# A change to a kernel

A Trainium2 kernel in Tile for eight cores. Each change is traced through the code before it is run; then its result is given, and at the end why.

## The inputs

From the reference program:

~~~python
D_MODEL = 1024
BATCH = 1
SEQ = 256
DEPTH = 2
CHUNK = 64
Q_BLOCK = 128
D_FF = 2816
EPS = 1e-6
MLA_HEADS = 8
MLA_NOPE = 64
MLA_ROPE = 32
MLA_QK = MLA_NOPE + MLA_ROPE
MLA_V = 64
Q_LORA = 256
KV_LORA = 128
ROPE_BASE = 10000.0
RWKV_HEADS = 8
RWKV_HEAD = 64
RWKV_W = RWKV_HEADS * RWKV_HEAD
DECAY_LORA = 64
A_LORA = 64
GATE_LORA = 160
GN_EPS = 64e-5
MLA_W = MLA_HEADS * MLA_V
MIX_W = MLA_W + RWKV_W
MLA_IN = Q_LORA + KV_LORA + MLA_ROPE
RWKV_SIZES = (RWKV_W, DECAY_LORA, RWKV_W, RWKV_W, A_LORA, GATE_LORA)
RWKV_IN = sum(RWKV_SIZES)
N_IN = MLA_IN + RWKV_IN
kernel_name = 'hybrid_mla_rwkv7_macaron_encoder'
f32 = jnp.float32
_drawn_inputs = setup_float32
def setup_float32(seed: int = 0) -> dict:
    key = jax.random.key(0)
    ks = jax.random.split(key, 40)
    cnt = [0]
    L = DEPTH
    def nxt():
        kk = ks[cnt[0]]
        cnt[0] += 1
        return kk
    def nrm(shape, scale):
        return jax.random.normal(nxt(), shape, jnp.float32) * scale
    def gain(shape):
        return 1.0 + nrm(shape, 0.05)
    def unif(shape, lo, hi):
        return jax.random.uniform(nxt(), shape, jnp.float32, lo, hi)
    return {
        'x': nrm((BATCH, SEQ, D_MODEL), 1.0),
        'ffn1_norm': gain((L, D_MODEL)),
        'ffn1_w_gate': nrm((L, D_MODEL, D_FF), D_MODEL ** -0.5),
        'ffn1_w_up': nrm((L, D_MODEL, D_FF), D_MODEL ** -0.5),
        'ffn1_w_down': nrm((L, D_FF, D_MODEL), D_FF ** -0.5),
        'mix_norm': gain((L, D_MODEL)),
        'w_in': nrm((L, D_MODEL, N_IN), D_MODEL ** -0.5),
        'q_lat_norm': gain((L, Q_LORA)),
        'w_q_up': nrm((L, Q_LORA, MLA_HEADS * MLA_QK), Q_LORA ** -0.5),
        'kv_lat_norm': gain((L, KV_LORA)),
        'w_kv_up': nrm((L, KV_LORA, MLA_HEADS * (MLA_NOPE + MLA_V)), KV_LORA ** -0.5),
        'q_norm': gain((L, MLA_QK)),
        'k_norm': gain((L, MLA_QK)),
        'shift_mu': unif((L, RWKV_IN), 0.0, 1.0),
        'w0': unif((L, RWKV_W), -4.0, 0.0),
        'w2': nrm((L, DECAY_LORA, RWKV_W), 0.5 * DECAY_LORA ** -0.5),
        'a0': nrm((L, RWKV_W), 0.1),
        'a2': nrm((L, A_LORA, RWKV_W), A_LORA ** -0.5),
        'g2': nrm((L, GATE_LORA, RWKV_W), GATE_LORA ** -0.5),
        'k_k': 0.85 + nrm((L, RWKV_W), 0.05),
        'k_a': gain((L, RWKV_W)),
        'r_k': nrm((L, RWKV_HEADS, RWKV_HEAD), 0.1),
        'gn_gain': gain((L, RWKV_W)),
        'gn_bias': nrm((L, RWKV_W), 0.02),
        'out_norm_mla': gain((L, MLA_W)),
        'out_norm_rwkv': gain((L, RWKV_W)),
        'w_out': nrm((L, MIX_W, D_MODEL), MIX_W ** -0.5),
        'ffn2_norm': gain((L, D_MODEL)),
        'ffn2_w_gate': nrm((L, D_MODEL, D_FF), D_MODEL ** -0.5),
        'ffn2_w_up': nrm((L, D_MODEL, D_FF), D_MODEL ** -0.5),
        'ffn2_w_down': nrm((L, D_FF, D_MODEL), D_FF ** -0.5),
    }
def setup_float32(seed=0):
    import zlib
    import numpy as np
    out = dict(_drawn_inputs(seed))
    spreads = {}
    factors = {'k_k': 2.86, 'gn_bias': 3.239, 'ffn2_norm': 2.701}
    for name, (base, spread) in spreads.items():
        noise = np.random.default_rng([zlib.crc32(name.encode()), seed]).standard_normal(out[name].shape)
        drawn = base * np.exp(spread * noise) if base else spread * noise
        out[name] = __import__('jax').numpy.asarray(drawn.astype(out[name].dtype))
    for name, factor in factors.items():
        out[name] = (out[name] * factor).astype(out[name].dtype)
    return out
def setup_inputs():
    return {k: jnp.asarray(v).astype(jnp.bfloat16) for k, v in setup_float32(0).items()}
~~~

## The kernel

This version passes the check below. Parts that the changes do not touch are left out, as marked.

~~~python
import math
import ml_dtypes
import numpy as np
import concourse.bass as bass
from concourse import mybir
BF = mybir.dt.bfloat16
F32 = mybir.dt.float32
AF = mybir.ActivationFunctionType
OP = mybir.AluOpType
AX = mybir.AxisListType
ALL = ("core_a", "core_b", "hbm")
GROUPS = [list(range(8))]
L = 2
EPS = 1e-6
GN_EPS = 64e-5
KAPPA = 0.5 * math.exp(-0.5)
CENTER = 128 * KAPPA
LEVELS = (2, 4, 8, 16, 32, 64)
def input_shard_spec():
    last3 = (None, None, ALL)
    last2 = (None, ALL)
    spec = {n: last3 for n in (
        "ffn1_w_gate", "ffn1_w_up", "ffn1_w_down", "ffn2_w_gate", "ffn2_w_up", "ffn2_w_down",
        "w_q_up", "w_kv_up", "w2", "a2", "g2", "w_out")}
    spec.update({n: last2 for n in (
        "mix_norm", "ffn2_norm", "w0", "a0", "k_k", "k_a", "gn_gain", "gn_bias",
        "out_norm_mla", "out_norm_rwkv")})
    spec["r_k"] = (None, ALL, None)
    return spec
class Plan:
    HOP, DMA_IN, DMA_OUT = 0.16, 1.4, 0.8
    def __init__(self, tc):
        self.tc, self.slot = tc, {}
        self.free = {}
        self.wend, self.rend = {}, {}
        self.pipe = 0.0
        self.gap = 0.0
        self.last_load = 0.0
        self.mark, self.filler, self.tensor = None, None, tc.nc.tensor
        self.written = set()
    def queue(self, eng, key):
        plan = self
        class Queue:
            def __getattr__(self, name):
                fn = getattr(eng, name)
                def record(*a, **k):
                    return Op(plan, key, name, lambda: fn(*a, **k), list(a) + list(k.values()), k)
                return record
        return Queue()
    def send(self, cc, sem, dst, src):
        def fn():
            inc = cc.remote_dma_broadcast_einops(dst, src, remote_sem=sem, repeat="R p f -> S p R f")
            cc.wait_inc(sem, inc, acquire=[dst])
        return Op(self, "G", "send", fn, [dst, src], {})
    def key(self, ap):
        return self.slot.get(ap.name, ap.name)
    def begin(self, op):
        t = self.free.get(op.eng, 0.0)
        if any(n in self.slot and n not in self.written for n in op.names):
            return None
        for n in op.reads:
            if n in self.wend:
                e, k = self.wend[n]
                t = max(t, e + (op.near if k == op.eng else self.HOP))
        for n in op.writes:
            if n in self.wend:
                e, k = self.wend[n]
                if k != "dma" or op.kind != "dma_start":
                    t = max(t, e + (0.0 if k == op.eng else self.HOP))
            for k, e in self.rend.get(n, {}).items():
                t = max(t, e + (0.0 if k == op.eng else self.HOP))
        if op.paced:
            t = max(t, self.last_load + op.paced)
        return t
    def issue(self, op, t):
        if op.eng == "T" and op.warm is not None and self.filler is not None:
            t0 = self.free.get("T", 0.0)
            for n in op.writes:
                if n in self.wend:
                    t0 = max(t0, self.wend[n][0] + (0.0 if self.wend[n][1] == "T" else self.HOP))
                for k, e in self.rend.get(n, {}).items():
                    t0 = max(t0, e + (0.0 if k == "T" else self.HOP))
            o = op.warm
            cols = min(o.free_size(), 128)
            c = max(cols * 0.000513, 0.033)
            for _ in range(int((t - 0.1 - t0) * 0.9 / c)):
                self.tensor.matmul(o[:, 0:cols], lhsT=self.filler[:, 0:o.shape[0]], rhs=self.filler[:, 0:cols], start=True, stop=True)
        ins = op.fn()
        self.written.update(op.outs)
        end = t + op.cost
        self.free[op.eng] = end
        if op.kind == "dma_start":
            if op.paced:
                self.last_load = t
                if self.mark is not None:
                    self.tc.add_manual_dep(ins.ins, self.mark, mybir.DependencyInfo(
                        mybir.DependencyClass.Sync, mybir.DependencyReason.DATA), reason="pace")
            s = max(end + self.DMA_IN, self.pipe)
            self.pipe = s + op.move
            end = self.pipe + self.DMA_OUT
        elif op.kind == "send":
            s = max(end + 0.4, self.pipe)
            self.pipe = s + op.move
            end = self.pipe + 0.4
        elif op.eng == "V":
            self.mark = ins.ins.name
        k = op.eng if op.kind not in ("dma_start", "send") else "dma"
        for n in op.reads:
            r = self.rend.setdefault(n, {})
            r[k] = max(r.get(k, 0.0), end)
        for n in op.writes:
            self.wend[n] = (end, k)
        return ins
    def run(self, gens):
        class Thread:
            pass
        threads = []
        def add(gen, parent):
            th = Thread()
            th.gen, th.parent, th.kids, th.head, th.cond = gen, parent, 0, None, None
            th.lazy = parent.lazy if parent is not None else 0.0
            threads.append(th)
            return th
        def advance(th):
            while True:
                try:
                    v = next(th.gen)
                except StopIteration:
                    threads.remove(th)
                    if th.parent is not None:
                        th.parent.kids -= 1
                        if th.parent.kids == 0:
                            advance(th.parent)
                    return
                if isinstance(v, Op):
                    v.paced = self.gap if v.eng == "D" and getattr(th, "paces", False) else 0.0
                    th.head = v
                    return
                if v[0] == "pace":
                    self.gap, th.paces = v[1], True
                elif v[0] == "lazy":
                    th.lazy = v[1]
                elif v[0] == "until":
                    if not v[1]():
                        th.cond = v[1]
                        return
                elif v[0] == "spawn":
                    th.kids = len(v[1])
                    for k in [add(g, th) for g in v[1]]:
                        advance(k)
                    return
        for th in [add(g, None) for g in gens]:
            advance(th)
        while threads:
            for th in list(threads):
                if th.cond is not None and th.cond():
                    th.cond = None
                    advance(th)
            best, bt, bk = None, None, None
            for th in threads:
                if th.head is not None:
                    t = self.begin(th.head)
                    if t is not None and (bk is None or t + th.lazy < bk - 1e-9):
                        best, bt, bk = th, t, t + th.lazy
            assert best is not None, "threads wait for each other"
            op, best.head = best.head, None
            self.issue(op, bt)
            advance(best)
class Op:
    def __init__(self, plan, eng, kind, fn, args, kw):
        self.eng, self.kind, self.fn, self.paced = eng, kind, fn, 0.0
        aps = [a[:] if not hasattr(a, "space") and hasattr(a, "tensor") else a for a in args if hasattr(a, "rearrange")]
        outs = [kw["out"]] if "out" in kw else aps[:1]
        if "accum_out" in kw:
            outs.append(kw["accum_out"])
        ins = [a for a in aps if all(a is not o for o in outs)]
        self.writes = [plan.key(a) for a in outs]
        self.reads = [plan.key(a) for a in ins]
        self.names = [a.name for a in ins]
        self.outs = [a.name for a in outs]
        self.warm = None
        if kind == "matmul" and kw["start"] and len(outs[0].shape) == 2 and outs[0].shape[1] >= 64 and outs[0].dtype == F32:
            self.warm = outs[0]
        self.near = {"V": 0.06, "S": 0.06, "G": 0.08}.get(eng, 0.0)
        self.move = 0.0
        o = outs[0]
        n = o.free_size()
        if kind == "dma_start":
            self.cost = {"D": 0.39, "G": 0.6}.get(eng, 0.1)
            runs = o.ap[-1][1] * (4 if o.dtype == F32 else 2)
            self.move = max(o.nbytes() / 345e3 * (2.0 if runs < 512 else 1.0), 0.0 if runs > 8 else 0.1)
        elif kind == "send":
            self.cost = 0.05
            self.move = o.nbytes() / 360e3
        elif eng == "T":
            f32 = ins[0].dtype == F32
            self.cost = max(n * 0.000513, 0.033) * (3.3 if f32 else 1.0)
        elif eng == "G":
            self.cost = 0.35 + 0.16 * n if OP.pow in args else 0.06 + n * 0.0025
        else:
            n = max([n] + [a.free_size() for a in ins[:1]])
            spaces = [str(a.space) for a in [o] + ins]
            ps = any("PSUM" in s for s in spaces)
            if eng == "S":
                self.cost = (0.06 if ps else 0.1) + n / 1200 + (0.09 if "accum_out" in kw else 0.0)
            else:
                rate = 0.96
                if not ps and all(a.dtype == BF for a in [o] + ins[:1]):
                    if kind in ("tensor_scalar", "tensor_copy"):
                        rate *= 4
                    elif kind == "tensor_tensor":
                        rate *= 2
                self.cost = 0.06 + n / rate / 1000
                if kind == "tensor_tensor_scan":
                    self.cost += n / 960
def _tables():
    i = np.arange(128)
    row, col = i[:, None], i[None, :]
    ident = (row == col).astype(np.float32)
    strict_up = (row < col).astype(np.float32)
    incl_up = (row <= col).astype(np.float32)
    mask4 = np.concatenate([strict_up, incl_up, strict_up, incl_up], axis=1)
    def off(s):
        return ((row // (2 * s) == col // (2 * s)) & ((row // s) % 2 == 1) & ((col // s) % 2 == 0)).astype(np.float32)
    m1 = off(1)
    lev = np.concatenate([off(s).T for s in LEVELS], axis=1)
    bf = np.concatenate([ident, mask4, m1, m1.T, lev], axis=1)
    pos = np.arange(256, dtype=np.float32)
    inv = (np.float32(10000.0) ** (-np.arange(0, 32, 2, dtype=np.float32) / np.float32(32))).astype(np.float32)
    ang = (pos[:, None] * inv[None, :]).astype(np.float32)
    c, s = np.cos(ang), np.sin(ang)
    cs = np.concatenate([c, c, -s, s], axis=1).reshape(2, 128, 64).transpose(1, 0, 2)
    attn = np.zeros((1, 256), np.float32)
    attn[0, :64] = 1.0
    attn[0, 192:] = -1e9
    return bf, np.ascontiguousarray(cs), attn, ident
def kernel(tc, ins, outs):
    nc = tc.nc
    plan = Plan(tc)
    V, S, G, T, D = (plan.queue(e, k) for e, k in (
# ... lines 241 to 243 left out
    NB = bf_np.shape[1]
# ... lines 245 to 251 left out
    with es:
# ... lines 253 to 257 left out
        def sb(shape, dt, name, pool=None, tag=None):
            t = (pool or wk).tile(shape, dt, name=name, tag=tag or name)
            plan.slot[t[:].name] = tag or name
            return t
        def bank(h, i, dt=F32):
            n = f"q{h}{i}"
            t = ps.tile([128, 512 if dt == F32 else 1024], dt, name=n, tag=n)
            plan.slot[t[:].name] = n
            return t
        flags = set()
        tab = sb([128, NB], BF, "tab", cst)
        id32t = sb([128, 128], F32, "id32", cst)
# ... lines 270 to 281 left out
        NP = 40
# ... lines 283 to 293 left out
        def consts():
            yield G.memset(pb[:], 0.0)
            yield G.memset(mhalf[:], -0.5)
            yield V.memset(ones[:], 1.0)
            plan.filler = ones
            yield V.memset(ones32[:], 1.0)
            yield V.memset(twos[:], 2.0)
            yield V.memset(onev[:, 0:1], 1.0 / 256)
            yield V.memset(onev[:, 1:2], 1.0 / 128)
            yield V.memset(cen[:, 0:1], CENTER)
            yield V.memset(cen[:, 1:2], -CENTER)
        lp = "l p -> p l"
        mu = ins["shift_mu"]
        def params():
            def col(c, n, src, p0=0, p1=128, eng=None):
                return (eng or D).dma_start(out=pb[p0:p1, c:c + n], in_=src)
            yield col(GM, 2, ins["mix_norm"].rearrange(lp))
            yield col(MU, 2, mu[:, 512:576].rearrange(lp), 0, 64)
# ... lines 312 to 322 left out
        def params_sync():
            def col(c, n, src, p0=0, p1=128):
                return D.dma_start(out=pb[p0:p1, c:c + n], in_=src)
            yield col(G1, 2, ins["ffn1_norm"][:, bass.ds(pid * 128, 128)].rearrange(lp))
            yield col(MU, 2, mu[:, bass.ds(pid * 64 + 1088, 64)].rearrange(lp), 64, 128)
            yield col(MU + 4, 2, mu[:, bass.ds(pid * 64, 64)].rearrange(lp), 0, 64)
            yield col(MU + 4, 2, mu[:, bass.ds(pid * 64 + 576, 64)].rearrange(lp), 64, 128)
        def derive():
            yield G.tensor_copy(pf[:, 0:NP], pb[:, 0:NP])
            yield G.tensor_scalar(pf[:, W0:W0 + 4], pf[:, W0:W0 + 4], 0.5, None, OP.mult)
            yield G.tensor_scalar(pf[:, KA:KA + 2], pf[:, KA:KA + 2], 0.5, None, OP.mult)
            yield G.tensor_scalar(pf[:, KA1:KA1 + 2], pf[:, KA:KA + 2], -1.0, 1.0, OP.mult, OP.add)
            for l in range(L):
                yield G.tensor_copy(mub[l][:], pb[:, MU:MU + 8].rearrange("p (t l) -> p t l", l=L)[:, :, l:l + 1].to_broadcast([128, 4, 128]))
            yield G.tensor_scalar(rows[:, :, 0:96], rows[:, :, 0:96], 96 ** -0.5, None, OP.mult)
        def load_rows():
            for n, a, w in (("q_norm", 0, 96), ("k_norm", 96, 96), ("gn_gain", 192, 64), ("gn_bias", 256, 64)):
                yield D.dma_start(out=rows[:, :, a:a + w],
                                  in_=ins[n].rearrange("(o l) w -> o l w", o=1).to_broadcast([128, L, w]))
            yield D.dma_start(out=csb[:], in_=t_cs[:, :, :])
            yield D.dma_start(out=atm[:], in_=t_at[:, :])
            yield D.dma_start(out=tab[:, 128:NB], in_=t_bf[:, 128:NB])
        W = {}
# ... lines 346 to 353 left out
        def load_gu(l, f):
            wg, wu, wd, wd2 = W[l, f]
            g = ins[f"ffn{f}_w_gate"][l].rearrange("(k p) c -> p k c", p=128)
            u = ins[f"ffn{f}_w_up"][l].rearrange("(k p) c -> p k c", p=128)
            for a in range(4):
                yield D.dma_start(out=wg[a][:], in_=g[:, 2 * a:2 * a + 2, :])
                yield D.dma_start(out=wu[a][:], in_=u[:, 2 * a:2 * a + 2, :])
        def load_dn(l, f):
            wg, wu, wd, wd2 = W[l, f]
            dn = ins[f"ffn{f}_w_down"][l].rearrange("(r c) d -> r c d", r=8)
            for a in (0, 4):
                yield D.dma_start(out=wd[:, a:a + 4].rearrange("p r e d -> p r (e d)"),
                                  in_=dn[a:a + 4, 0:256, :].rearrange("r (p e) d -> p r (e d)", e=2))
            for a in (0, 4):
                yield D.dma_start(out=wd2[:, a:a + 4], in_=dn[a:a + 4, 256:352, :].rearrange("r p d -> p r d"))
# ... lines 369 to 378 left out
            for a in (0, 2, 4, 6):
                yield D.dma_start(out=win[:, a:a + 2, 512:928], in_=src[:, a:a + 2, 0:416])
            yield D.dma_start(out=lor[0:64, 0:64], in_=ins["w2"][l])
            yield D.dma_start(out=lor[0:64, 64:128], in_=ins["a2"][l])
            yield D.dma_start(out=lor[0:64, 128:192], in_=ins["g2"][l][0:64, :])
            yield D.dma_start(out=lor[0:96, 192:256], in_=ins["g2"][l][64:160, :])
            yield D.dma_start(out=wq[:], in_=ins["w_q_up"][l].rearrange("(t p) c -> p t c", p=128))
            yield D.dma_start(out=wkv[:], in_=ins["w_kv_up"][l])
            for h in range(2):
                yield D.dma_start(out=wo[64 * h:64 * h + 64],
                                  in_=ins["w_out"][l][512 * h:512 * h + 512, :].rearrange("(r p) d -> p r d", p=64))
        xbuf, sbuf_, ybuf, abuf = {}, {}, {}, {}
        shared = []
        for h in range(2):
            for i in range(3):
                xbuf[h, i] = xbuf[h, i + 3] = sb([128, 8, 128], BF, f"xr{h}{i}", rp)
                sbuf_[h, i] = sbuf_[h, i + 3] = sb([128, 8, 1], F32, f"sr{h}{i}", rp)
                shared += [xbuf[h, i][:], sbuf_[h, i][:]]
            xbuf[h, 6] = xbuf[h, 0]
            ybuf[h, 0] = ybuf[h, 1] = sb([128, 8, 66], F32, f"yr{h}", rp)
            shared.append(ybuf[h, 0][:])
            for j in range(3):
                abuf[h, j] = sb([128 if j < 2 else 96, 8, 128], BF, f"ar{h}{j}", rp)
                shared.append(abuf[h, j][:])
        NSEM = 2 * (11 + L + 3 * 2 * L)
        cc = es.enter_context(tc.collective(replica_groups=GROUPS, shared_outs=shared, sems=NSEM))
        sems = iter(cc.sems)
        def gather(dst, src):
            yield plan.send(cc, next(sems), dst, src)
        def bfv(ap):
            return ap.bitcast(BF)
        ss0 = [sb([128, 1], F32, f"ss0{h}", cst) for h in range(2)]
        x32 = [sb([128, 128], F32, f"x32{h}", tag=f"cum{h}") for h in range(2)]
        xT = [sb([128, 128], F32, f"xT{h}", cst) for h in range(2)]
        xt_tok = [sb([128, 128], F32, f"xtok{h}", cst) for h in range(2)]
        state = {}
        def par(*gens):
            yield ("spawn", gens)
        def until(d, k):
            yield ("until", lambda: k in d)
        def send_x(h, i, gcol):
            xs = sb([128, 128], BF, f"xs{h}")
            yield V.tensor_scalar(xs[:], xT[h][:], pf[:, gcol:gcol + 1], None, OP.mult)
            sq = sb([128, 128], BF, f"xsq{h}")
            yield S.activation(sq[:], xT[h][:], AF.Square)
            yield from gather(xbuf[h, i][:], xs[:])
            m = bank(h, 3)
            yield T.matmul(m[:, 0:1], lhsT=sq[:], rhs=ones[:, 0:1], start=True, stop=True)
            ss = sb([128, 1], F32, f"ss{h}")
            yield V.tensor_scalar(ss[:], m[:, 0:1], 1.0 / 1024, EPS / 8, OP.mult, OP.add)
            yield from gather(sbuf_[h, i][:], ss[:])
        def rstd_of(h, i, res, tl=None):
            red = sb([128, 1], F32, f"red{h}")
            if i == 0:
                yield V.tensor_scalar(red[:], ss0[h][:], 1.0 / 1024, EPS, OP.mult, OP.add)
            else:
                yield V.reduce_sum(red[:], sbuf_[h, i][:].rearrange("p r o -> p (r o)"), axis=AX.X)
            r = sb([128, 1], F32, f"rstd{h}")
            yield G.tensor_tensor(r[:], red[:], mhalf[:, 0:1], OP.pow)
            m = bank(h, 3)
            yield T.matmul(m[:, 0:128], lhsT=r[:].to_broadcast([128, 128]), rhs=id32, start=True, stop=True)
            rbc = sb([128, 128], F32, f"rbc{h}")
            yield S.copy(rbc[:], m[:, 0:128])
            res += [r, rbc]
            if tl is not None:
                tl["res"] = res
        def ffn(l, f, h, xi, final):
            wg, wu, wd, wd2 = W[l, f]
            xb = xbuf[h, xi] if xi else xb0[h]
            res, tl = [], {}
            pj = {}
            def gate():
                for j in range(3):
                    M = 128 if j < 2 else 96
                    p = bank(h, j)
                    for n, w in ((0, wg), (1, wu)):
                        for k in range(8):
                            if j < 2:
                                lhs = w[k // 2][:, k % 2, 0:256].rearrange("p (m e) -> p e m", e=2)[:, j, :]
                            else:
                                lhs = w[k // 2][:, k % 2, 256:352]
                            yield T.matmul(p[0:M, 128 * n:128 * n + 128], lhsT=lhs, rhs=xb[:, k, :], start=k == 0, stop=k == 7)
                    pj[j] = p
            def acts():
                yield from until(tl, "res")
                for j in range(3):
                    yield from until(pj, j)
                    yield from act(j, pj[j])
            def act(j, p):
                M = 128 if j < 2 else 96
                gu = sb([128, 2, 128], BF, f"gu{h}", tag=(f"LM{h}", f"pr2{h}")[j % 2])
                yield V.tensor_tensor(gu[0:M], p[0:M, 0:256].rearrange("p (a t) -> p a t", a=2),
                                res[1][0:M].unsqueeze(1).to_broadcast([M, 2, 128]), OP.mult)
                th = sb([128, 128], BF, f"th{h}", tag=f"th{h}{j % 2}")
                yield S.activation(th[0:M], gu[0:M, 0, :], AF.Tanh, scale=0.5)
                t2 = sb([128, 128], BF, f"t2{h}", tag=f"t2{h}{j % 2}")
                yield V.scalar_tensor_tensor(t2[0:M], th[0:M], 1.0, gu[0:M, 0, :], OP.add, OP.mult)
                snd = sb([M, 128], BF, f"as{h}{j}", tag=f"as{h}{j}")
                yield V.tensor_tensor(snd[:], t2[0:M], gu[0:M, 1, :], OP.mult)
                yield from gather(abuf[h, j][:], snd[:])
            yield from par(rstd_of(h, xi, res, tl), gate(), acts())
            yield from until(flags, ("d", l, f))
            p = bank(h, 3)
            for j in range(3):
                a = abuf[h, j]
                for rk in range(8):
                    w = wd[:, rk, j, :] if j < 2 else wd2[:, rk, :]
                    lhs, rhs = (a[:, rk, :], w) if final else (w, a[:, rk, :])
                    yield T.matmul(p[:, 0:128], lhsT=lhs, rhs=rhs, start=(j == 0 and rk == 0), stop=(j == 2 and rk == 7))
            if final:
                o = sb([128, 128], BF, f"os{h}")
                yield V.scalar_tensor_tensor(o[:], p[:, 0:128], 0.25, xt_tok[h][:], OP.mult, OP.add)
                yield from gather(xbuf[h, 6][:], o[:])
                yield D.dma_start(out=out[0, 128 * h:128 * h + 128, :].rearrange("t (r d) -> t r d", r=8), in_=xbuf[h, 6][:])
            else:
                yield V.scalar_tensor_tensor(xT[h][:], p[:, 0:128], 0.25, xT[h][:], OP.mult, OP.add)
        def mix(l, h, xi):
            win, lor, wq, wkv, wo = W[l, "m"]
            xb = xbuf[h, xi]
            res = []
            tl = {}
            def proj(p, c, c0, M=128):
                for k in range(8):
                    yield T.matmul(p[0:M, c:c + 128], lhsT=win[:, k, c0:c0 + M], rhs=xb[:, k, :], start=k == 0, stop=k == 7)
            def proj_ab():
                pA = bank(h, 0)
                yield from proj(pA, 0, 0)
                yield from proj(pA, 128, 288)
                tl["pA"] = pA
                pB = bank(h, 1)
                yield from proj(pB, 0, 128)
                yield from proj(pB, 128, 416)
                tl["pB"] = pB
                yield from proj_c()
            def proj_c():
                pC = bank(h, 2)
                yield from proj(pC, 0, 512)
                yield from proj(pC, 128, 640)
                yield from proj(pC, 256, 768)
                for k in range(8):
                    yield T.matmul(pC[:, 384:416], lhsT=xb[:, k, :], rhs=win[:, k, 896:928], start=k == 0, stop=k == 7)
                tl["pC"] = pC
            ym = sb([128, 128], BF, f"ym{h}")
            ysn = sb([128, 66], F32, f"ysn{h}")
            def rwkv():
                yield from until(tl, "res")
                sx, rbc = tl["res"]
                rbc2 = rbc[:].unsqueeze(1).to_broadcast([128, 2, 128])
                P = sb([128, 4, 129], BF, f"P{h}{l}", cst)
                if h == 0:
                    yield G.memset(P[:, :, 0:1], 0.0)
                else:
                    yield from until(state, ("P", l))
                    yield G.tensor_copy(P[:, :, 0:1], state["P", l][:, :, 128:129])
                dd = sb([128, 4, 128], BF, f"dd{h}")
                def raw(g, p):
                    yield V.tensor_tensor(P[:, g:g + 2, 1:129], p[:, 0:256].rearrange("p (a t) -> p a t", a=2), rbc2, OP.mult)
                    yield V.tensor_tensor(dd[:, g:g + 2, :], P[:, g:g + 2, 0:128], P[:, g:g + 2, 1:129], OP.subtract)
# ... lines 537 to 541 left out
                kT = sb([64, 128], BF, f"kT{h}")
                yield from until(tl, "pA")
                yield from raw(0, tl["pA"])
                yield V.tensor_tensor(dd[:, 0:2, :], dd[:, 0:2, :], mub[l][:, 0:2, :], OP.mult)
                yield V.tensor_tensor(s_wa[:], dd[0:64, 0:2, :], P[0:64, 0:2, 1:129], OP.add)
                tw = sb([64, 128], BF, f"tw{h}")
                yield S.activation(tw[:], s_w, AF.Tanh)
                yield from until(tl, "pB")
                yield from raw(2, tl["pB"])
                state["P", l] = P
                yield V.tensor_tensor(dd[:, 2, :], dd[:, 2, :], mub[l][:, 2, :], OP.mult)
                yield V.tensor_tensor(kT[:], dd[64:128, 2, :], P[64:128, 2, 1:129], OP.add)
                kx = sb([64, 128], BF, f"kx{h}")
                kx2 = sb([64, 128], BF, f"kx2{h}")
                yield S.activation(kx2[:], kT[:], AF.Square, scale=pf[0:64, KK + l:KK + l + 1])
                yield V.tensor_scalar(kx[:], kT[:], pf[0:64, KK + l:KK + l + 1], None, OP.mult)
                yield V.tensor_tensor(rT[:], dd[0:64, 2, :], P[0:64, 2, 1:129], OP.add)
                mz = bank(h, 3)
                yield T.matmul(mz[0:64, 128:256], lhsT=lor[0:64, 64:128], rhs=s_a, start=True, stop=True)
# ... lines 561 to 566 left out
                yield G.memset(cum[:, 0:1], 0.0)
                yield V.tensor_tensor_scan(cum[:, 1:129], ones32[0:64, :], thw[:], 0.0, OP.add, OP.add)
                mk = bank(h, 0)
                yield T.matmul(mk[:, 0:1], lhsT=kx2[:], rhs=twos[:, 0:1], start=True, stop=True)
                kn = sb([128, 1], F32, f"kn{h}")
                yield V.tensor_scalar(kn[:], mk[:, 0:1], 2e-24, -1.0, OP.max, OP.mult)
                yield V.reciprocal(kn[:], kn[:])
                mk2 = bank(h, 0)
                yield T.matmul(mk2[0:64, 0:128], lhsT=kn[:].to_broadcast([128, 64]), rhs=id32, start=True, stop=True)
                E = sb([64, 129], BF, f"E{h}")
# ... lines 577 to 581 left out
                bb = sb([64, 128], BF, f"bb{h}")
                yield V.scalar_tensor_tensor(bb[:], tha[:], 1.0, kx[:], OP.add, OP.mult)
                kf = sb([64, 128], BF, f"kf{h}")
                yield S.activation(kf[:], tha[:], AF.Identity, bias=pf[0:64, KA1 + l:KA1 + l + 1], scale=pf[0:64, KA + l:KA + l + 1])
                kp = sb([64, 128], BF, f"kp{h}")
                yield V.tensor_tensor(kp[:], kT[:], kf[:], OP.mult)
                AR = sb([64, 2, 128], BF, f"AR{h}")
                BK = sb([64, 2, 128], BF, f"BK{h}")
# ... lines 590 to 599 left out
                LM = sb([128, 512], BF, f"LM{h}")
                TM = sb([128, 128], BF, f"TM{h}0")
                TT = sb([128, 128], BF, f"TT{h}0")
                LT = sb([128, 6, 128], BF, f"LT{h}")
                def level_mask(e, n):
                    m = n if n < 2 else 5
                    yield e.tensor_tensor(LT[:, n:m + 1], LM[:, 0:128].unsqueeze(1).to_broadcast([128, m + 1 - n, 128]),
                                          lev[:, 128 * n:128 * m + 128].rearrange("p (a t) -> p a t", t=128), OP.mult)
                    for i in range(n, m + 1):
                        tl["lev", i] = 1
                LR = sb([128, 384], BF, f"LR{h}")
                def back():
                    yield from level_mask(V, 1)
                    yield G.tensor_tensor(s_vg[:], dd[64:128, 0:2, :], P[64:128, 0:2, 1:129], OP.add)
                    tl["vg"] = 1
                    yield from level_mask(V, 2)
                    yield V.tensor_tensor(LM[:, 128:512], LR[:], mask4[:, 128:512], OP.mult)
                    tl["LM"] = 1
                    yield G.tensor_tensor(dd[0:96, 3, :], dd[0:96, 3, :], mub[l][0:96, 3, :], OP.mult)
                    yield G.tensor_tensor(s_g1[:], dd[0:96, 3, :], P[0:96, 3, 1:129], OP.add)
                    tl["g1"] = 1
                def vt():
                    yield from until(tl, "vg")
                    mt = bank(h, 3, BF)
                    yield T.transpose(mt[:, 0:64], s_v, ident[0:64, 0:64])
# ... lines 625 to 640 left out
                for n in range(6):
                    if n > 0:
                        yield from until(tl, ("lev", n))
                    mx = bank(h, 0)
                    yield T.matmul(mx[:, 0:128], lhsT=LT[:, n, :], rhs=TM[:], start=True, stop=n > 0)
                    if n == 0:
                        yield T.matmul(mx[:, 0:128], lhsT=LT[:, n, :], rhs=ident, start=False, stop=True)
                    X = sb([128, 128], BF, f"X{h}")
# ... lines 649 to 662 left out
                    if n < 5:
                        yield V.tensor_copy(M2[:], my[:, 0:128])
                        TM = M2
                    T2 = sb([128, 128], BF, f"TT{h}{(n + 1) % 2}")
                    yield S.copy(T2[:], my[:, 128:256])
                    TT = T2
                yield from until(tl, "LM")
                yield from until(tl, "vbk")
                vbk = tl["vbk"]
                Vt = vbk[:, 0:64]
                mr = bank(h, 0)
                if h == 1:
                    yield from until(state, ("S", l))
                yield T.matmul(mr[:, 0:64], lhsT=LM[:, 256:384], rhs=Vt, start=True, stop=h == 0)
                if h == 1:
                    S0 = state["S", l]
                    yield T.matmul(mr[:, 0:64], lhsT=AR[:, 0, :], rhs=S0[:], start=False, stop=True)
                RH = sb([128, 64], BF, f"RH{h}")
# ... lines 681 to 683 left out
                U = sb([128, 64], BF, f"U{h}")
# ... lines 685 to 694 left out
                ve = sb([128, 1], F32, f"ve{h}")
                yield V.tensor_scalar(ve[:], mv[:, 1:2], GN_EPS, None, OP.add)
                rg = sb([128, 1], F32, f"rg{h}")
                yield G.tensor_tensor(rg[:], ve[:], mhalf[:, 0:1], OP.pow)
                yield from until(tl, "gg")
                yn = sb([128, 64], F32, f"yn{h}")
                yield V.scalar_tensor_tensor(yn[:], mY[:, 0:64], mv[:, 0:1], tl["gg"][:], OP.subtract, OP.mult)
                if h == 0:
# ... lines 703 to 709 left out
                    state["S", l] = S0
                yield V.scalar_tensor_tensor(ym[:, 64:128], yn[:], rg[:], tl["gb"][:], OP.mult, OP.add)
                jk = sb([128, 64], F32, f"jk{h}")
                yield S.activation(jk[:], ym[:, 64:128], AF.Square, accum_out=ysn[:, 65:66])
            def pool_side():
                yield ("lazy", 0.8)
                yield from until(tl, "L0")
                yield from tl["L0"]()
            def vt_side():
                yield ("lazy", 0.5)
                yield from until(tl, "vt")
                yield from tl["vt"]()
            def gate_bonus():
                yield ("lazy", 1.0)
                yield from until(tl, "gin")
                rT, kp, Vt, s_g0, s_g1 = tl["gin"]
                yield from until(tl, "g1")
                rkp = sb([64, 128], BF, f"rkp{h}")
                yield G.tensor_scalar(rkp[:], kp[:], pf[0:64, RK + l:RK + l + 1], None, OP.mult)
# ... lines 729 to 731 left out
                yield S.activation(tg[0:96, 1, :], s_g1[0:96], AF.Tanh, scale=0.5)
                yield from until(flags, ("lor", l))
                mg = bank(h, 3)
                yield T.matmul(mg[:, 0:64], lhsT=ones[0:64, :], rhs=lor[0:64, 128:192], start=True, stop=False)
# ... lines 736 to 741 left out
                vb = sb([128, 64], F32, f"vb{h}")
                yield V.scalar_tensor_tensor(vb[:], Vt, bon[:], rows[:, l, 256:320], OP.mult, OP.add)
                gg = sb([128, 64], F32, f"gg{h}")
                gb = sb([128, 64], F32, f"gb{h}")
# ... lines 746 to 748 left out
            def mla():
                yield ("lazy", 0.5)
                yield from until(tl, "pC")
                yield from until(tl, "res")
                sx, rbc = tl["res"]
                pC = tl["pC"]
# ... lines 755 to 771 left out
                sg = sb([128, 2], F32, f"sg{h}")
                yield V.tensor_scalar(sg[:], mq[:, 224:226], sx2[:], EPS, OP.mult, OP.add)
                sgp = sb([128, 2], F32, f"sgp{h}")
                yield G.tensor_tensor(sgp[:], sg[:], mhalf[:, 0:2], OP.pow)
# ... lines 776 to 785 left out
                for i in range(2):
                    yield S.activation(qk2[:, i, :], qk[:, i, :], AF.Square, accum_out=sr[:, i:i + 1])
                yield V.tensor_scalar(sr[:], sr[:], 1.0 / 96, EPS, OP.mult, OP.add)
                rr = sb([128, 2], F32, f"rr{h}")
                yield G.tensor_tensor(rr[:], sr[:], mhalf[:, 0:2], OP.pow)
# ... lines 791 to 794 left out
                yield G.tensor_tensor(qg[:, :, 64:96], qg[:, :, 64:96], cos, OP.mult)
                yield G.tensor_tensor(qg[:, :, 64:96], qg[:, :, 64:96], rot[:], OP.add)
                qf = sb([128, 2, 96], BF, f"qf{h}")
                for i in range(2):
# ... lines 799 to 801 left out
                yield T.transpose(mqt[0:96, 128:256], qf[:, 1, :], ident)
                qkT = sb([96, 2, 128], BF, f"qkT{h}{l}", cst)
                yield S.copy(qkT[:], mqt[0:96, 0:256].rearrange("p (a t) -> p a t", a=2))
                state["a", l, h] = (qkT, Vm)
                K = 128 * (h + 1)
                if h == 1:
                    yield from until(state, ("a", l, 0))
                msc = bank(h, 2)
                for b in range(h + 1):
                    kT_b = state["a", l, b][0]
                    yield T.matmul(msc[:, 128 * b:128 * b + 128], lhsT=qkT[:, 0, :], rhs=kT_b[:, 1, :], start=True, stop=b < h)
                yield T.matmul(msc[:, 128 * h:128 * h + 128], lhsT=atm[:, 0:128], rhs=atm[:, 128:256], start=False, stop=True)
                nm = sb([128, 1], F32, f"nm{h}")
                yield V.reduce_max(nm[:], msc[:, 0:K], axis=AX.X, negate=True)
                pr = sb([128, 256], BF, f"pr{h}")
                sm = sb([128, 1], F32, f"sm{h}")
                yield S.activation(pr[:, 0:K], msc[:, 0:K], AF.Exp, bias=nm[:], accum_out=sm[:])
                mpt = bank(h, 2, BF)
                for b in range(h + 1):
                    yield T.transpose(mpt[:, 128 * b:128 * b + 128], pr[:, 128 * b:128 * b + 128], ident)
                pT = sb([128, 256], BF, f"pT{h}")
                yield S.copy(pT[:, 0:K], mpt[:, 0:K])
                rs = sb([128, 1], F32, f"rs{h}")
                yield V.reciprocal(rs[:], sm[:])
                mo = bank(h, 2)
                for b in range(h + 1):
                    yield T.matmul(mo[:, 0:64], lhsT=pT[:, 128 * b:128 * b + 128], rhs=state["a", l, b][1][:], start=b == 0, stop=b == h)
                yield V.tensor_scalar(ym[:, 0:64], mo[:, 0:64], rs[:], None, OP.mult)
                jk2 = sb([128, 64], F32, f"jk2{h}")
                yield S.activation(jk2[:], ym[:, 0:64], AF.Square, accum_out=ysn[:, 64:65])
            yield from par(rstd_of(h, xi, res, tl), proj_ab(), rwkv(), pool_side(), vt_side(), mla(), gate_bonus())
            myt = bank(h, 2, BF)
            yield T.transpose(myt[:, 0:128], ym[:], ident)
            yield V.tensor_scalar(bfv(ysn[:, 0:64]), myt[:, 0:128], pf[:, GO + l:GO + l + 1], None, OP.mult)
            yr = ybuf[h, l]
            yield from gather(yr[:], ysn[:])
            po = (bank(h, 0), bank(h, 1))
            for half in range(2):
                q0 = 64 * half
                for r in range(8):
                    yield T.matmul(po[half][:, 0:128], lhsT=wo[q0:q0 + 64, r, :],
                             rhs=yr[q0:q0 + 64, r, 0:64].bitcast(BF), start=r == 0, stop=r == 7)
            yred = sb([128, 2], F32, f"yred{h}")
            yield V.reduce_sum(yred[:], yr[:, :, 64:66].rearrange("p r c -> p c r"), axis=AX.X)
            yield V.tensor_scalar(yred[:], yred[:], 1.0 / 512, EPS, OP.mult, OP.add)
            yrs = sb([128, 2], F32, f"yrs{h}")
            yield G.tensor_tensor(yrs[:], yred[:], mhalf[:, 0:2], OP.pow)
            mbc = bank(h, 3)
            for i in range(2):
                yield T.matmul(mbc[:, 128 * i:128 * i + 128], lhsT=yrs[:, i:i + 1].to_broadcast([128, 128]), rhs=id32, start=True, stop=True)
            bc2 = sb([128, 256], F32, f"bc2{h}", tag=f"LT{h}")
            yield S.copy(bc2[:], mbc[:, 0:256])
            pr2 = sb([128, 256], F32, f"pr2{h}")
            yield V.tensor_tensor(pr2[:, 0:128], po[0][:, 0:128], bc2[:, 0:128], OP.mult)
            yield V.tensor_tensor(xT[h][:], xT[h][:], pr2[:, 0:128], OP.add)
            yield V.tensor_tensor(pr2[:, 128:256], po[1][:, 0:128], bc2[:, 128:256], OP.mult)
            yield V.tensor_tensor(xT[h][:], xT[h][:], pr2[:, 128:256], OP.add)
        def start(h):
            yield V.tensor_copy(x32[h][:], x_my[:, h, :])
            m = bank(h, 3)
            yield T.transpose(m[:, 0:128], x32[h][:], id32)
            yield V.tensor_copy(xT[h][:], m[:, 0:128])
        def first(h):
            sqj = sb([128, 1024], BF, "sqj", tag="LT0")
            yield S.activation(sqj[:], x_in[:, h, :], AF.Square, accum_out=ss0[h][:])
            mb = bank(h, 2, BF)
            for k in range(8):
                yield T.transpose(mb[:, 128 * k:128 * k + 128], x_in[:, h, 128 * k:128 * k + 128], ident)
            mb3 = mb[:].rearrange("p (k t) -> p k t", k=8)
            for a in (0, 4):
                yield V.tensor_tensor(xb0[h][:, a:a + 4, :], mb3[:, a:a + 4, :],
                                      g1b[:, a:a + 4].unsqueeze(2).to_broadcast([128, 4, 128]), OP.mult)
        def mark(k, g):
            yield from g
            flags.add(k)
        def lead():
            yield D.dma_start(out=x_in[:, 0, :], in_=ins["x"][0][0:128, :])
            yield D.dma_start(out=tab[:, 0:128], in_=t_bf[:, 0:128])
            yield D.dma_start(out=g1b[:], in_=ins["ffn1_norm"][0].rearrange("(k p) -> p k", p=128))
            g = load_gu(0, 1)
            for _ in range(4):
                yield next(g)
            yield D.dma_start(out=x_in[:, 1, :], in_=ins["x"][0][128:256, :])
            yield from g
            yield D.dma_start(out=id32, in_=t_id[:, :])
            yield D.dma_start(out=x_my[:], in_=ins["x"][0][:, bass.ds(pid * 128, 128)].rearrange("(h p) d -> p h d", p=128))
            yield from mark(("d", 0, 1), load_dn(0, 1))
            yield from params()
            yield from mark("ps", params_sync())
            yield from mark(("m", 0), load_mix(0))
            yield from mark("rows", load_rows())
            yield ("pace", 1.7)
            yield from load_gu(0, 2)
            yield from mark(("d", 0, 2), load_dn(0, 2))
            yield from load_gu(1, 1)
            yield from mark(("d", 1, 1), load_dn(1, 1))
            yield from mark(("m", 1), load_mix(1))
            yield from load_gu(1, 2)
            yield from mark(("d", 1, 2), load_dn(1, 2))
        def stream(h):
            yield from par(first(h), start(h), ffn(0, 1, h, 0, False))
            for l in range(L):
                if l:
                    yield from ffn(l, 1, h, 3 * l, False)
                yield from until(flags, "params")
                yield from send_x(h, 3 * l + 1, GM + l)
                yield from until(flags, ("m", l))
                yield from mix(l, h, 3 * l + 1)
                yield from send_x(h, 3 * l + 2, G2 + l)
                if l == L - 1:
                    m = bank(h, 3)
                    yield T.transpose(m[:, 0:128], xT[h][:], id32)
                    yield S.copy(xt_tok[h][:], m[:, 0:128])
                yield from ffn(l, 2, h, 3 * l + 2, l == L - 1)
                if l < L - 1:
                    yield from send_x(h, 3 * l + 3, G1 + l + 1)
        def params_all():
            yield ("lazy", 1.0)
            yield from until(flags, "ps")
            yield from until(flags, "rows")
            yield from mark("params", derive())
            for l in range(L):
                yield from until(flags, ("m", l))
                lor = W[l, "m"][1]
                yield G.tensor_scalar(lor[0:64, 128:192], lor[0:64, 128:192], 0.5, None, OP.mult)
                yield G.tensor_scalar(lor[0:96, 192:256], lor[0:96, 192:256], 0.5, None, OP.mult)
                flags.add(("lor", l))
        with tc.manual_schedule():
            plan.run([consts(), lead(), params_all(), stream(0), stream(1)])
~~~

## The check

Each version is built for the chip and then run in the instruction-level simulator with its race detector on. The run must end, and the outputs must be finite and agree with the reference within bounds. A version can fail by a data race, a semaphore race, a deadlock, NaN or inf, wrong values, a read of memory that it has not written, or a refusal by the build. The simulator fills memory that was never written with NaN and refuses most reads of bytes that still belong to an earlier tile. Tile gives a tile its slot at its first write; tiles of one tag take their slots in the order in which the code first writes them, while other ready work may be reordered; a deadlock over slots is found when the kernel is built.

## Change 1, to the kernel above

~~~diff
--- before.py
+++ after.py
@@ -55,7 +55,7 @@
     def key(self, ap):
         return self.slot.get(ap.name, ap.name)
     def begin(self, op):
-        t = self.free.get(op.eng, 0.0)
+        t = 0.0
         if any(n in self.slot and n not in self.written for n in op.names):
             return None
         for n in op.reads:
@@ -71,7 +71,7 @@
                 t = max(t, e + (0.0 if k == op.eng else self.HOP))
         if op.paced:
             t = max(t, self.last_load + op.paced)
-        return t
+        return t, max(t, self.free.get(op.eng, 0.0))
     def issue(self, op, t):
         if op.eng == "T" and op.warm is not None and self.filler is not None:
             t0 = self.free.get("T", 0.0)
@@ -160,8 +160,11 @@
             for th in threads:
                 if th.head is not None:
                     t = self.begin(th.head)
-                    if t is not None and (bk is None or t + th.lazy < bk - 1e-9):
-                        best, bt, bk = th, t, t + th.lazy
+                    if t is None:
+                        continue
+                    k = (max(t[1], t[0] + th.lazy), t[0] + th.lazy)
+                    if bk is None or k < bk:
+                        best, bt, bk = th, t[1], k
             assert best is not None, "threads wait for each other"
             op, best.head = best.head, None
             self.issue(op, bt)
@@ -448,6 +451,8 @@
             res, tl = [], {}
             pj = {}
             def gate():
+                if xi == 0:
+                    yield from until(flags, ("x0", h))
                 for j in range(3):
                     M = 128 if j < 2 else 96
                     p = bank(h, j)
@@ -871,6 +876,7 @@
             for a in (0, 4):
                 yield V.tensor_tensor(xb0[h][:, a:a + 4, :], mb3[:, a:a + 4, :],
                                       g1b[:, a:a + 4].unsqueeze(2).to_broadcast([128, 4, 128]), OP.mult)
+            flags.add(("x0", h))
         def mark(k, g):
             yield from g
             flags.add(k)
~~~

### Trace

1. Hunks in order.
   - `begin` starts from `t = 0.0` and returns a pair: the time at which the operands are ready, and that time raised to the engine's free time.
   - The pick in `run` skips `None` and compares `(max(t[1], t[0] + th.lazy), t[0] + th.lazy)`. It passes `t[1]` to `issue`.
   - `gate` in `ffn` waits for `("x0", h)` when `xi == 0`. It touches `xb0[h]` and banks `q{h}0..2`.
   - `first` adds that flag after its two vector writes of `xb0[h]`.
   - No tag, shape, index or semaphore count changes. What changes is the order in which instructions are written.

2. Is the new return type consumed everywhere? The only printed caller of `begin` is the loop in `run`. `bt` is `t[1]`, a float, so `issue`, `self.last_load = t` and the filler arithmetic still receive a number. The early `return None` is caught by `if t is None: continue`. The tuple `k` compares with the tuple `bk`. The type change is sound.

3. What does the new key do? With `lazy` 0 it is `(t[1], t[0])`: the earliest start, as before, but a tie on a busy engine now goes to the operation ready first instead of to the earlier thread. With `lazy` 0.8, ready at 10 and engine free at 12, the old key was 12.8 and the new one is `(12, 10.8)`. A lazy thread therefore moves ahead sooner once it has waited. Program order among threads may change, so every place where order rested on timing needs a test.

4. Can an operation now read bytes whose write comes later in the program? `begin` refuses only tiles never written at all (`n not in self.written`), so tiles filled in parts are the suspects.
   - `xb0[h]`: two `V.tensor_tensor` writes, `a` in (0, 4). After the first, the name counts as written, and k = 4..7 of `gate` would read the other half. The flag is added only when `first` advances past the second write, so all 48 matmuls of `gate` come later.
   - `x_in`: two DMAs, halves 0 and 1. `first(1)` passes the name test after the first. By the model's costs the first DMA ends near 0.39 + 1.4 + 0.76 + 0.8 = 3.35, so the Square for h = 1 starts no earlier than 3.51. The second half is the eighth load on `D`, at 7 × 0.39 = 2.73. It is issued first, and its later `wend` then governs.
   - `tab`: `ident` is columns 0:128. `mask4` and `lev` come in `load_rows`, before flag `"rows"`; `params_all` waits for that, and `stream` waits for `"params"` before `mix`.
   - `pb`: `params` and `params_sync` both precede flag `"ps"`. `wd` has `("d", l, f)`. The scaled columns of `lor` have `("lor", l)`.

   None of these is a read before its write.

5. Can the new `until` stall? `first(h)` and `ffn(0, 1, h, 0, False)` are siblings in one `par`, and `first` needs nothing from `gate`: it takes `x_in`, `ident`, `g1b` and bank `q{h}2`. After its last write, `advance` runs `flags.add`. The next trip of `run` tests `th.cond()` and advances `gate`. For layer 1 and for `f` = 2, `xi` is nonzero and the wait is skipped. The wait also puts both reads of `mb` in `q{h}2` before `gate` at j = 2 writes that bank. No cycle forms.

6. Can a bank's new tile be written before an old tile's pending read? The two threads without a flag between them are `start(h)` and `rstd_of` with i = 0, both on `q{h}3`. Take E as the modelled end of the `id32` load.
   - `rstd_of`: `r` comes from `ss0`, through `red` and the pow. For h = 0 the matmul is ready at E + 0.16 and costs 0.066 × 3.3 = 0.22; for h = 1 it waits longer, for `r`. Gate matmuls compete, but an accumulating one has a ready time at the end of its own predecessor, so the older-ready rstd matmul wins ties. For h = 0 it ends near E + 0.45. The `S.copy` read for h = 0 starts near E + 0.6.
   - `start`: `x_my` is 64 KiB in short runs, 0.38 after `id32`. The `x32` copy starts at about E + 0.54 and takes 0.19 per half, so the transposes are ready near E + 0.89 and E + 1.08.

   For h = 0 the copy starts before the transpose, so it is written first. Vector contention delays the transposes, and it can delay `red` too. The Tanh operations need `tl["res"]`, set after the copy, and so do not occupy the scalar engine first. For h = 0 the order stays matmul, copy, transpose, copy. The margin there is at least about 0.25; for h = 1 this order is not shown.

7. Is `q{h}3` safe inside `mix`? `rwkv` waits for `tl["res"]`, set after the `S.copy` of `rstd_of`, before writing `mz`. The printed users of `tha` and `thw`, the `bb` product, `kf` and the scan, are in the `rwkv` thread ahead of `LM` and of the `back` chain. `vt` waits for `"vg"`, set in `back`. `gate_bonus` waits for `"gin"`, which carries `Vt`, and for `"g1"`; its middle and the end of `vt` are left out. `rwkv` then waits for `"gg"`, and `mbc` follows the `par` join. The printed chain is by flags, not by time.

8. Other banks and tags. `q{h}0`: `pA` is read by `raw(0)` before `mk`, and `mk`, `mk2`, `mx`, `mr` follow in one thread. `q{h}2`: `pC` is flagged, then `mla` runs in sequence, with some lines left out. `LM{h}` and `pr2{h}` serve `gu` in `acts`, one thread, and `mix` starts only after `ffn` has ended. `sqj` under `LT0` is never read back, and both halves run microseconds before `mix` uses that tag. `LT`: levels 1 to 5 are guarded by `("lev", n)`.

9. Cross-core order. `next(sems)` is taken when each send is reached, so the pairing follows the simulated order, which depends on `plan` and not on the core. All eight cores run the same program. Reuse of `xbuf[h, i]` by i + 3 still comes after later exchanges that depend on every core's reads. The Trainium skill requires cross-engine waits for data dependencies. Under Tile these are generated from the written order, and that order keeps each printed producer before its consumer.

10. Weighing. The riskiest new access is the gate's read of the second half of `xb0[h]` under earliest-ready ties; `yield from until(flags, ("x0", h))` closes it. The `q{h}3` overlap of `start` and `rstd_of` rests on modelled times and holds with a margin for h = 0. What remains is risk in the unprinted parts, such as how `LR` is filled and where `"gin"` is set, because aged lazy threads now run earlier. A deadlock over a slot would be the likeliest failure there. The forecast is that the version passes.

Verdict before the run: it passes the check (chance of passing: 80 in 100).

### Result

The version passed the check.

## Why change 1 passed

A near version read memory that it had not written, or went out of bounds:

~~~text
concourse.bass_interp.WorkerFailure: Worker process crashed during simulation: 1 (exit code 1), 2 (exit code 1), 3 (exit code 1), 4 (exit code 1), 5 (exit code 1), 7 (exit code 1), 8 (exit code 1)
Worker 1 raised RuntimeError: Attempt to read data for sbuf tensor xb00_129 (id: 24) accessed memory that's uninitialized
(The other workers' errors are in this exception's `raised`, and on stderr.)
~~~

From that version to this one:

~~~diff
--- before.py
+++ after.py
@@ -452,4 +452,6 @@
             pj = {}
             def gate():
+                if xi == 0:
+                    yield from until(flags, ("x0", h))
                 for j in range(3):
                     M = 128 if j < 2 else 96
@@ -875,4 +877,5 @@
                 yield V.tensor_tensor(xb0[h][:, a:a + 4, :], mb3[:, a:a + 4, :],
                                       g1b[:, a:a + 4].unsqueeze(2).to_broadcast([128, 4, 128]), OP.mult)
+            flags.add(("x0", h))
         def mark(k, g):
             yield from g
~~~

The place that could most easily break is `xb0[h]`. `first` fills it with two vector writes, `for a in (0, 4)`, in one thread, and `gate` reads all eight slices through `rhs=xb[:, k, :]` in a sibling thread.

The guard in `begin` goes by tile name: `self.written.update(op.outs)` marks the whole tile after the first half is issued. It therefore cannot hold back k = 4 to 7. Under the new key, `gate`'s matmuls can be chosen between the two writes, so the read of the second half stands in the program before its write, and dependencies drawn from that order do not cover it. Before the change no flag held this order either; it rested on modelled times and, on a tie, on the earlier thread.

`yield from until(flags, ("x0", h))` and `flags.add(("x0", h))`, placed after the loop, let `gate` start only once both writes are issued.

The near version lacks exactly these lines, has the same picking rule, and stopped with `sbuf tensor xb00_129` read as `uninitialized`. The name `xb00` fits `xb0[0]`; the message does not name the reading instruction, but in the printed code only `gate` reads `xb0[h]`, and k = 4 to 7 are the slices that the first write leaves unfilled. The rule about `written` comes from the code; the refusal of unwritten bytes comes from the checker.

On a chip. No chip run of this version is shown, and a pass in the simulator leaves that open.

The trace in hindsight. Step 4 decided it: after the first write "the name counts as written, and k = 4..7 of `gate` would read the other half", closed by the flag. Step 5 rightly found no stall.

Step 4's "the eighth load on `D`" holds: `lead` issues `x_in` half 0, `tab`, `g1b`, four loads of `load_gu`, then half 1, at 7 × 0.39 = 2.73.

Step 6 is wrong to name `start(h)` and `rstd_of` as the only two threads on `q{h}3` without a flag between them. The down product of `ffn`, `p = bank(h, 3)`, is also in a sibling thread of `start(h)`, and no flag orders it after the copy into `xT[h]`; that order too rests on modelled times.

Step 6 rests on modelled times, and steps 7, 8 and 10 on left-out lines. The pass settles for the simulator the doubts about `q{h}3`, `"gin"`, `LR` and a slot deadlock.

To carry over. When a change alters the order in which a scheduler writes instructions, check each tile filled by several writes whose reader is in another thread: a guard that goes by tile name opens after the first write, so a flag after the last one, or something else that keeps the reader behind it, is needed.
